# A change to a kernel

A Trainium2 kernel in Tile. Each change is traced through the code before it is run; then its result is given, and at the end why.

## The inputs

From the reference program:

~~~python
D_MODEL = 1024
BATCH = 1
SEQ = 512
DEPTH = 2
EPS = 1e-6
GLA_HEADS = 4
GLA_DK = 128
GLA_DV = 256
GLA_GATE_RANK = 16
GLA_GATE_TAU = 16.0
GLA_CHUNK = 64
GLA_PROJ = GLA_HEADS * (2 * GLA_DK + 2 * GLA_DV) + GLA_GATE_RANK
SWA_HEADS = 16
SWA_KV_HEADS = 4
SWA_GROUP = SWA_HEADS // SWA_KV_HEADS
SWA_HEAD_DIM = 64
SWA_WINDOW = 128
SWA_BLOCK = 128
ROT_DIM = SWA_HEAD_DIM // 4
ROPE_THETA = 500000.0
PEER_HEADS = 8
PEER_N_KEYS = 128
PEER_EXPERTS = PEER_N_KEYS * PEER_N_KEYS
PEER_TOPK = 16
PEER_QDIM = 256
PEER_BLOCK = 128
kernel_name = "yoco_gla_swa_sink_peer_block"
_drawn_inputs = setup_inputs
def setup_inputs(seed: int = 0) -> dict:
    key = jax.random.key(seed)
    ks = jax.random.split(key, 24)
    n_a = DEPTH // 2
    n_b = DEPTH - n_a
    D = D_MODEL
    f32 = jnp.float32
    def nrm(k, shape, scale):
        return jax.random.normal(k, shape, f32) * scale
    positions = (jax.random.randint(ks[2], (BATCH, 1), 0, 4096, dtype=jnp.int32)
                 + jnp.arange(SEQ, dtype=jnp.int32)[None, :])
    return {
        "x": nrm(ks[0], (BATCH, SEQ, D), 1.0),
        "c": nrm(ks[1], (BATCH, D), 1.0),
        "positions": positions,
        "mod_w": nrm(ks[3], (DEPTH, D, 6 * D), 0.5 * D ** -0.5),
        "mod_b": nrm(ks[4], (DEPTH, 6 * D), 0.02),
        "norm_g": 1.0 + nrm(ks[5], (DEPTH, 2, D), 0.02),
        "gla_w_in": nrm(ks[6], (n_a, D, GLA_PROJ), D ** -0.5),
        "gla_w_g2": nrm(ks[7], (n_a, GLA_GATE_RANK, GLA_HEADS * GLA_DK), GLA_GATE_RANK ** -0.5),
        "gla_b_g2": nrm(ks[8], (n_a, GLA_HEADS * GLA_DK), 0.1),
        "gla_norm_g": 1.0 + nrm(ks[9], (n_a, GLA_DV), 0.02),
        "gla_w_out": nrm(ks[10], (n_a, GLA_HEADS * GLA_DV, D), (GLA_HEADS * GLA_DV) ** -0.5),
        "kv_mod_w": nrm(ks[11], (D, 2 * D), 0.5 * D ** -0.5),
        "kv_mod_b": nrm(ks[12], (2 * D,), 0.02),
        "kv_norm_g": 1.0 + nrm(ks[13], (D,), 0.02),
        "kv_w": nrm(ks[14], (D, 2 * SWA_KV_HEADS * SWA_HEAD_DIM), D ** -0.5),
        "swa_w_q": nrm(ks[15], (n_b, D, SWA_HEADS * SWA_HEAD_DIM), D ** -0.5),
        "swa_sinks": nrm(ks[16], (n_b, SWA_HEADS), 0.5),
        "swa_w_out": nrm(ks[17], (n_b, SWA_HEADS * SWA_HEAD_DIM, D), (SWA_HEADS * SWA_HEAD_DIM) ** -0.5),
        "peer_w_q": nrm(ks[18], (DEPTH, D, PEER_HEADS * PEER_QDIM), D ** -0.5),
        "peer_subkeys": nrm(ks[19], (DEPTH, 2, PEER_N_KEYS, PEER_QDIM // 2), (PEER_QDIM // 2) ** -0.5),
        "peer_u": nrm(ks[20], (DEPTH, PEER_EXPERTS, D), D ** -0.5),
        "peer_v": nrm(ks[21], (DEPTH, PEER_EXPERTS, D), PEER_HEADS ** -0.5),
        "final_norm_g": 1.0 + nrm(ks[22], (D,), 0.02),
    }
def setup_inputs(seed=0):
    import zlib
    import numpy as np
    out = dict(_drawn_inputs(seed))
    spreads = {}
    factors = {'norm_g': 3.698,
     'gla_b_g2': 4.578,
     'gla_norm_g': 7.888,
     'kv_mod_b': 8.0,
     'kv_norm_g': 8.0,
     'swa_sinks': 64.0,
     'final_norm_g': 8.078}
    for name, (base, spread) in spreads.items():
        noise = np.random.default_rng([zlib.crc32(name.encode()), seed]).standard_normal(out[name].shape)
        drawn = base * np.exp(spread * noise) if base else spread * noise
        out[name] = __import__('jax').numpy.asarray(drawn.astype(out[name].dtype))
    for name, factor in factors.items():
        out[name] = (out[name] * factor).astype(out[name].dtype)
    return out
~~~

## The kernel

This version passes the check below. Parts that the changes do not touch are left out, as marked.

~~~python
import math
from contextlib import ExitStack, contextmanager
import concourse.bass as bass
import concourse.tile as tile
from concourse import mybir
from concourse.bass import ds, ts
from concourse.masks import make_identity
from concourse._compat import with_exitstack
F32 = mybir.dt.float32
F32R = mybir.dt.float32r
F16 = mybir.dt.float16
I32 = mybir.dt.int32
U32 = mybir.dt.uint32
AF = mybir.ActivationFunctionType
ALU = mybir.AluOpType
AX = mybir.AxisListType
PSUM = bass.MemoryType.PSUM
P = 128
D = 1024
KT = 8
S = 512
NB = 4
EPS = 1e-6
HG = 4
DV = 256
CH = 64
NH = 8
NK = 128
TOPK = 16
NE = NK * NK
ROWS = [16, 8, 5, 4, 3, 2, 2, 2] + [1] * 8
NCAND = sum(ROWS)
STARTS = [sum(ROWS[:a]) for a in range(16)]
TD = 384
NBD = 3
TG = 16
OB = 2
NA = 12
AHEAD = 4
GSC = 2.0 ** 14
PACE = [[1.0] * 16 + [2.25] * 16 + [2.9] * 64 + [3.5] * 32, [1.0] * 16 + [2.0] * 16 + [2.3] * 64 + [2.7] * 32]
@with_exitstack
def kernel_body(ctx, tc, x, c_col, pos, mod_w, mod_b, norm_g, w_in, w_gl, w_g2, b_g2, gla_ng, gla_wo,
# ... lines 44 to 46 left out
    const = ctx.enter_context(tc.tile_pool(name="const", bufs=1))
    mid = ctx.enter_context(tc.tile_pool(name="mid", bufs=1))
    dram = ctx.enter_context(tc.tile_pool(name="dram", bufs=1, space=bass.MemoryType.DRAM))
    psa = ctx.enter_context(tc.tile_pool(name="psa", bufs=1, space=PSUM))
# ... lines 51 to 53 left out
    def prio(base):
        class _Prio:
            def __enter__(self):
                self.save = tc.cur_priority
                tc.cur_priority = marks.get(base, base)
            def __exit__(self, *a):
                marks[base] = tc.cur_priority
                tc.cur_priority = self.save
        return _Prio()
    def cload(ap, shape, name, dt=F32):
        t = const.tile(shape, dt, tag=name, name=name)
        nc.sync.dma_start(t, ap)
        return t
    ident = const.tile([P, P], F32, tag="ident", name="ident")
    make_identity(nc, ident)
    ones1 = const.tile([P, 1], F32, tag="ones1", name="ones1")
    nc.vector.memset(ones1, 1.0)
    epsb = const.tile([P, 1], F32, tag="epsb", name="epsb")
    nc.vector.memset(epsb, EPS)
    starts = const.tile([P, 16, TOPK], F16, tag="starts", name="starts")
    for j in range(16):
        nc.gpsimd.memset(starts[:, j, :], float(STARTS[j]))
    iob = const.tile([P, NK, TG], F16, tag="iob", name="iob")
    nc.gpsimd.iota(iob, [[1, NK], [0, TG]], base=0, channel_multiplier=0, allow_small_or_imprecise_dtypes=True)
    c_sb = cload(c_col, [P, KT], "c_sb")
    cs = const.tile([P, KT], F32, tag="cs", name="cs")
# ... lines 80 to 84 left out
    grow = [dram.tile([1, D], F32, name=f"grow{l}", tag=f"grow{l}") for l in range(2)]
    xs = [dram.tile([P, D], F32, name=f"xs{b}", tag=f"xs{b}") for b in range(NB)]
    def ps_tile(env, kind):
        pool, tag, bufs = env.psum[kind]
        if not isinstance(tag, str):
            pool, tag, bufs = tag[env.turn % len(tag)]
            env.turn += 1
        return pool.tile([P, 512], F32, tag=tag, name=f"ps_{kind}", bufs=bufs)
    def stream_w(env, ap):
        pool, tag, n, bufs = env.w
        r = []
        for kt in range(0, KT, n):
            t = pool.tile([P, n, 512], F32, tag=tag, name="w", bufs=bufs)
            nc.sync.dma_start(t, ap[kt // 4, :, kt % 4:kt % 4 + n, :])
            r.append(t)
        return lambda kt: r[kt // n][:, kt % n, :]
    def gemv(env, w_ap, chunks, b_sb, r):
        def finish(ch, col):
            nc.vector.tensor_tensor(r[:, ts(ch, 4)], col[:, 0:4], b_sb[:, ts(ch, 4)], op=ALU.add)
        pending = None
        for ch in chunks:
            acc = env.tmp.tile([P, 512], F32, tag="gacc", name="gacc", bufs=2)
# ... lines 107 to 118 left out
    def mod_scale(sc, g, name):
        a = const.tile([P, KT], F32, tag=name, name=name)
        nc.vector.scalar_tensor_tensor(a, sc, 1.0, g, op0=ALU.add, op1=ALU.mult)
        return a
    def rstd_of(env, src, n, scr):
        ss = env.small.tile([P, 1], F32, tag="ss", name="ss")
        nc.scalar.activation(scr, src, AF.Square, accum_out=ss)
        sd = env.small.tile([P, 1], F32, tag="sd", name="sd")
        nc.scalar.activation(sd, ss, AF.Sqrt, bias=epsb, scale=1.0 / n)
        r = env.small.tile([P, 1], F32, tag="rs", name="rs")
        nc.vector.reciprocal(r, sd)
        return r
    def modulate_T(env, X, *mods):
        xn = env.big.tile([P, D], F32, tag=env.xn, name="xn")
        r = rstd_of(env, X, D, xn)
        nc.scalar.mul(xn, X, r)
        for half in range(2):
            pt = ps_tile(env, "tr")
            for q in range(4):
                nc.tensor.transpose(pt[:, ts(q, P)], xn[:, ts(half * 4 + q, P)], ident)
            for m, (A, B, hT) in enumerate(mods):
                for q in range(4):
                    kt = half * 4 + q
                    if m:
                        nc.vector.tensor_scalar(hT[:, kt, :], pt[:, ts(q, P)], A[:, kt:kt + 1], B[:, kt:kt + 1],
                                                op0=ALU.mult, op1=ALU.add)
                    else:
                        nc.scalar.activation(hT[:, kt, :], pt[:, ts(q, P)], AF.Identity, bias=B[:, kt:kt + 1],
                                             scale=A[:, kt:kt + 1])
    def transpose8(env, src, dst):
        for half in range(2):
            pt = ps_tile(env, "tr")
            for q in range(4):
                nc.tensor.transpose(pt[:, ts(q, P)], src[:, ts(half * 4 + q, P)], ident)
            nc.scalar.copy(dst[:, ts(half, 4), :], pt.rearrange("p (k t) -> p k t", t=P))
    def bcast_half(env, col, half, dst):
        pt = ps_tile(env, "tr")
        for q in range(4):
            kt = half * 4 + q
            nc.tensor.matmul(pt[:, ts(q, P)], col[:, kt:kt + 1].to_broadcast([P, P]), ident, start=True, stop=True)
        nc.scalar.copy(dst, pt)
    def gated_add(env, X, half, y, gate):
        t = env.tmp.tile([P, 512], F32, tag=env.t2k, name="ga")
        nc.vector.tensor_tensor(t, y, gate, op=ALU.mult)
        nc.vector.tensor_tensor(X[:, ts(half, 512)], X[:, ts(half, 512)], t, op=ALU.add)
    def rope_tables():
        p_sb = cload(pos, [P, NB], "p_sb", I32)
        pf = const.tile([P, NB], F32, tag="pf", name="pf")
        nc.vector.tensor_copy(pf, p_sb)
        inv = const.tile([P, KT], F32, tag="inv", name="inv")
# ... lines 169 to 171 left out
        ang = const.tile([P, NB, 8], F32, tag="ang", name="ang")
# ... lines 173 to 176 left out
        pieces = []
        rest = two_pi
        for lsb in (2.0 ** -4, 2.0 ** -11, 2.0 ** -18):
            v = math.floor(rest / lsb) * lsb
            pieces.append(v)
            rest -= v
        pieces.append(rest)
        k = const.tile([P, NB, 8], F32, tag="kk", name="kk")
        nc.vector.tensor_scalar(k, ang, 1.0 / two_pi, magic, op0=ALU.mult, op1=ALU.add)
        nc.vector.tensor_scalar_add(k, k, -magic)
        for v in pieces:
            nc.vector.scalar_tensor_tensor(ang, k, -v, ang, op0=ALU.mult, op1=ALU.add)
        lim = math.pi * (1 - 2.0 ** -22)
        t = const.tile([P, NB, 8], F32, tag="angt", name="angt")
        nc.vector.tensor_scalar(t, ang, -lim, lim, op0=ALU.max, op1=ALU.min)
        sn = const.tile([P, NB, 8], F32, tag="sn", name="sn")
        nc.scalar.activation(sn, t, AF.Sin)
        c2 = const.tile([P, NB, 8], F32, tag="c2", name="c2")
        nc.vector.tensor_scalar(c2, ang, math.pi / 2, -two_pi, op0=ALU.is_gt, op1=ALU.mult)
        nc.vector.scalar_tensor_tensor(c2, ang, math.pi / 2, c2, op0=ALU.add, op1=ALU.add)
        nc.vector.tensor_scalar(c2, c2, -lim, lim, op0=ALU.max, op1=ALU.min)
        co = const.tile([P, NB, 8], F32, tag="co", name="co")
        nc.scalar.activation(co, c2, AF.Sin)
        return co, sn
    def rope(env, t, nh, b):
        v = t.rearrange("p (h d) -> p h d", d=64)
        x1, x2 = v[:, :, 0:8], v[:, :, 8:16]
        cb = co[:, b, :].unsqueeze(1).to_broadcast([P, nh, 8])
        sb = sn[:, b, :].unsqueeze(1).to_broadcast([P, nh, 8])
        r = [env.small.tile([P, nh, 8], F32, tag=f"rope{i}", name=f"rope{i}", bufs=1) for i in range(4)]
        for o, a, m in ((r[0], x1, cb), (r[1], x2, sb), (r[2], x2, cb), (r[3], x1, sb)):
            nc.vector.tensor_tensor(o, a, m, op=ALU.mult)
        nc.vector.tensor_tensor(x1, r[0], r[1], op=ALU.subtract)
        nc.vector.tensor_tensor(x2, r[2], r[3], op=ALU.add)
    def split_rows(src, H, L, eng=nc.vector):
        nc.scalar.copy(H, src)
        eng.tensor_tensor(L, src, H.bitcast(F32), op=ALU.subtract)
    def split_w(env, ap):
        pool, n, bufs = env.w3
        for kt in range(0, KT, n):
            t = pool.tile([P, n, 512], F32, tag="w3", name="w3", bufs=bufs)
            nc.sync.dma_start(t, ap[kt // 4, :, kt % 4:kt % 4 + n, :])
            H = pool.tile([P, n, 512], F32R, tag="w3H", name="w3H", bufs=bufs)
            L = pool.tile([P, n, 512], F32R, tag="w3L", name="w3L", bufs=bufs)
            split_rows(t, H, L)
            for e in range(n):
                yield kt + e, H[:, e, :], L[:, e, :]
    def mm3k(out, kt, ah, al, bh, bl):
        nc.tensor.matmul(out, ah, bh, start=kt == 0, stop=False)
        nc.tensor.matmul(out, ah, bl, start=False, stop=False)
        nc.tensor.matmul(out, al, bh, start=False, stop=kt == KT - 1)
    def mm3(out, pairs):
        for i, p in enumerate(pairs):
            mm3k(out, i, *p)
    def gla(mod, mod_first, mod_more, finish):
        left = ExitStack()
        gq = left.enter_context(tc.tile_pool(name="gq", bufs=1, reuse_waits="tile"))
        def mm_tile():
            return ps_tile(env, "mm")
        qt = gq.tile([P, HG, S], F32, name="qt")
        kt_ = gq.tile([P, HG, S], F32, name="kt_")
        kd = gq.tile([P, NB, HG, P], F32, name="kd")
        dec = gq.tile([P, HG, S // CH], F32, name="dec")
        V = gq.tile([P, NB, D], F32, name="V")
        SG = gq.tile([P, NB, D], F32, name="SG")
        mask = gq.tile([P, P], U32, name="mask")
        st = gq.tile([P, HG, DV], F32, name="st")
        scT = [gq.tile([P, P], F32, tag=f"scT{i}", name="scT") for i in range(2)]
        ng = gq.tile([P, 2], F32, name="ng")
        nc.sync.dma_start(ng, gla_ng)
        nc.vector.memset(st, 0.0)
        for t in scT:
            nc.vector.memset(t, 0.0)
        with tc.tile_pool(name="gla", bufs=1, reuse_waits="tile") as gp1, \
                tc.tile_pool(name="glaps", bufs=1, space=PSUM, reuse_waits="tile") as gps:
            env = Env()
            env.psum = {"tr": (gps, "tr", 2), "mm": (gps, "mm", 4)}
            env.small, env.big, env.xn = gp1, gp1, "xn"
            env.w3 = (gp1, 2, 2)
            hHg = gp1.tile([P, KT, S], F32R, tag="hHg", name="hHg")
            hLg = gp1.tile([P, KT, S], F32R, tag="hLg", name="hLg")
            xT = V.rearrange("p b d -> p (b d)").rearrange("p (k t) -> p k t", t=S)
            for b in range(NB):
                xt = gp1.tile([P, D], F32, tag="xt", name="xt", bufs=2)
                nc.sync.dma_start(xt, x[ts(b, P), :])
                xn = gp1.tile([P, D], F32, tag="xn", name="xn")
                r = rstd_of(env, xt, D, xn)
# ... lines 264 to 274 left out
            wgl = gp1.tile([P, KT, 16], F32, name="wgl")
            nc.sync.dma_start(wgl, w_gl)
            wglH = gp1.tile([P, KT, 16], F32R, name="wglH")
            wglL = gp1.tile([P, KT, 16], F32R, name="wglL")
            split_rows(wgl, wglH, wglL)
            wg2 = gp1.tile([16, 512], F32, name="wg2")
            nc.sync.dma_start(wg2, w_g2)
            bg2 = gp1.tile([P, HG], F32, name="bg2")
            nc.sync.dma_start(bg2, b_g2)
            seg = gp1.tile([P, S], F32, name="seg")
            nc.vector.memset(seg, 1.0)
            nc.vector.memset(seg.rearrange("p (c t) -> p c t", t=CH)[:, :, 0:1], 0.0)
            maskf = gp1.tile([P, P], F32, name="maskf")
# ... lines 288 to 294 left out
            glT = gp1.tile([16, S], F32, name="glT")
# ... lines 296 to 306 left out
            Z, AZ = (SG[:, 2 * e:2 * e + 2, :].rearrange("p b d -> p (b d)").rearrange("p (h t) -> p h t", t=S)
# ... lines 308 to 315 left out
            for h in range(HG):
# ... lines 317 to 319 left out
                bT = gp1.tile([P, S], F32, name="bT")
# ... lines 321 to 325 left out
                dl = gp1.tile([P, S], F32, name="dl")
# ... lines 327 to 347 left out
        with tc.tile_pool(name="gla2", bufs=1, reuse_waits="tile") as g2, \
                tc.tile_pool(name="glaps2", bufs=1, space=PSUM, reuse_waits="tile") as gps:
# ... lines 350 to 356 left out
            gate = g2.tile([P, D], F32, tag="gate", name="gate")
            for half in range(2):
                bcast_half(env, mod[:, 16:24], half, gate[:, ts(half, 512)])
            for b in range(NB):
                O = g2.tile([P, D], F32, name="O")
                for h in range(HG):
# ... lines 363 to 376 left out
                    scr = g2.tile([P, DV], F32, name="scr")
# ... lines 378 to 380 left out
                oT = g2.tile([P, KT, P], F32, name="oT")
# ... lines 382 to 387 left out
                xt = g2.tile([P, D], F32, tag="xt", name="xt2")
# ... lines 389 to 397 left out
    def topk16(pool, sets, n):
        rest = [pool.tile([P, n], F32, tag=f"s2_{n}", name="s2", bufs=len(sets)) for _ in sets]
        for src, v, i in sets:
            nc.vector.max(v[:, 0:8], src)
        for (src, v, i), s2 in zip(sets, rest):
            nc.vector.match_replace(s2, v[:, 0:8], src, -3.0e38)
        for (src, v, i), s2 in zip(sets, rest):
            nc.vector.max(v[:, 8:16], s2)
        for src, v, i in sets:
            nc.vector.max_index(i[:, 0:8], v[:, 0:8], src)
        for (src, v, i), s2 in zip(sets, rest):
            nc.vector.max_index(i[:, 8:16], v[:, 8:16], s2)
    def lookup(pool, key, codes, table, name):
        eq = pool.tile([P, 16, NH, TOPK], F16, tag="eq", name="eq")
        k4 = key.rearrange("p (h k) -> p h k", k=TOPK).unsqueeze(1).to_broadcast([P, 16, NH, TOPK])
        nc.vector.tensor_tensor(eq, codes.unsqueeze(2).to_broadcast([P, 16, NH, TOPK]), k4, op=ALU.is_equal)
        nc.vector.tensor_tensor(eq, eq, table, op=ALU.mult)
# ... lines 415 to 418 left out
        o = pool.tile([P, NH * TOPK], F32, tag=name, name=name)
# ... lines 420 to 422 left out
    def route(pool, v16, i16):
        v4 = v16.rearrange("p (h two) k -> p h two k", two=2)
        fi = pool.tile([P, 2, TOPK, NH], F16, tag="fi", name="fi")
        nc.vector.tensor_copy(fi, i16.rearrange("p (h two) k -> p two k h", two=2))
        def table(vals):
            tab = pool.tile([P, 16, NH, TOPK], F16, tag="tab", name="tab")
            nc.scalar.copy(tab, vals.unsqueeze(3).to_broadcast([P, 16, NH, TOPK]))
            return tab
# ... lines 431 to 433 left out
        cand = pool.tile([P, NH, NCAND], F32, tag="cand", name="cand")
# ... lines 435 to 442 left out
        cv = pool.tile([P, NH, TOPK], F32, tag="cv", name="cv")
        ci = pool.tile([P, NH, TOPK], U32, tag="ci", name="ci")
        for h4 in range(0, NH, 4):
            topk16(pool, [(cand[:, h, :], cv[:, h, :], ci[:, h, :]) for h in range(h4, h4 + 4)], NCAND)
        cif = pool.tile([P, NH * TOPK], F16, tag="cif", name="cif")
        nc.vector.tensor_copy(cif, ci.rearrange("p h k -> p (h k)"))
        row = pool.tile([P, NH * TOPK], F16, tag="row", name="row")
        nc.vector.tensor_scalar(row, cif, float(STARTS[1]), float(STARTS[1]), op0=ALU.is_ge, op1=ALU.mult)
        for s0, s1 in zip(STARTS[1:7], STARTS[2:8]):
            t = pool.tile([P, NH * TOPK], F16, tag="rowt", name="rowt", bufs=2)
            nc.vector.tensor_scalar(t, cif, float(s1), float(s1 - s0), op0=ALU.is_ge, op1=ALU.mult)
            nc.vector.tensor_tensor(row, row, t, op=ALU.add)
        t = pool.tile([P, NH * TOPK], F16, tag="rowt", name="rowt", bufs=2)
# ... lines 456 to 460 left out
        g = pool.tile([P, NH, TOPK], F32, tag="g", name="g")
        nc.vector.tensor_tensor(g, cv, cv[:, :, 0:1].to_broadcast([P, NH, TOPK]), op=ALU.subtract)
        nc.scalar.activation(g, g, AF.Exp)
        sm = pool.tile([P, NH], F32, tag="sm", name="sm")
        nc.vector.tensor_reduce(sm, g, AX.X, ALU.add)
        rs = pool.tile([P, NH], F32, tag="rsm", name="rsm")
# ... lines 467 to 469 left out
    def route_front(env, l, hT, rp):
        v16 = rp.tile([P, 16, TOPK], F32, tag="v16", name="v16")
        i16 = rp.tile([P, 16, TOPK], U32, tag="i16", name="i16")
        wpool, wtag, _, wbufs = env.w
        for ch in range(4):
            pq = ps_tile(env, "mm")
            for q in range(4):
                w = wpool.tile([P, KT, P], F32, tag=wtag, name="w", bufs=wbufs)
                nc.sync.dma_start(w, peer_wq[l, ch * 4 + q])
                for kt in range(KT):
                    nc.tensor.matmul(pq[:, ts(q, P)], w[:, kt, :], hT[:, kt, :], start=kt == 0, stop=kt == KT - 1)
            qq = env.big.tile([P, 512], F32, tag=env.qq, name="qq")
            nc.scalar.copy(qq, pq)
            psc = ps_tile(env, "sc")
            for q in range(4):
                nc.tensor.matmul(psc[:, ts(q, P)], qq[:, ts(q, P)], sk_sb[l][:, q % 2, :], start=True, stop=True)
            sc = env.tmp.tile([P, 512], F32, tag=env.t2k, name="scg", bufs=env.scb)
            nc.scalar.copy(sc, psc)
            topk16(rp, [(sc[:, ts(q, P)], v16[:, ch * 4 + q, :], i16[:, ch * 4 + q, :]) for q in range(4)], NK)
        return route(rp, v16, i16)
    def route_block(env, l, b, hT, rp):
        g, i1, i2 = route_front(env, l, hT, rp)
        e = b - 1
        pt = ps_tile(env, "tr")
        for q, t in enumerate((i1, i2, g.rearrange("p h k -> p (h k)"))):
            nc.tensor.transpose(pt[:, ts(q, P)], t, ident)
        nc.scalar.copy(i1T[e], pt[:, 0:P])
        nc.scalar.copy(i2T[e], pt[:, P:2 * P])
        gT = rp.tile([P, P], F32, tag="gT", name="gT")
        nc.scalar.mul(gT, pt[:, 2 * P:3 * P], GSC)
        nc.scalar.copy(ghl[e][:, 0, :], gT)
        nc.vector.tensor_tensor(ghl[e][:, 1, :], gT, ghl[e][:, 0, :], op=ALU.subtract)
    def dense(l, yps, obase):
        Y = []
        first = []
        with tc.tile_pool(name="dna", bufs=1, reuse_waits="tile") as da, \
                tc.tile_pool(name="dno", bufs=1, reuse_waits="tile") as do_, \
                tc.tile_pool(name="dns", bufs=1, reuse_waits="tile") as ds_, \
                tc.tile_pool(name="dnb", bufs=1, reuse_waits="tile") as dp, \
                tc.tile_pool(name="dnw", bufs=1, reuse_waits="tile") as dw:
            slots = [(dw if i == 3 else ds_ if i else da).tile([P, 16, TD], F32, tag=f"wg{i}", name=f"wg{i}")
                     for i in range(4)]
            ahead = slots[0]
            def slot(m):
                return slots[(1, 2, 3, 0)[m % 4]]
            def group(qt, t16, base=obase):
                if qt == 0:
                    pm = yps.tile([P, 16, 32], F32, tag=f"y{t16 % (3 if t16 < 16 else 6)}", name="pm0")
                else:
                    pm = psa.tile([P, 16, 32], F32, tag="pm", name="pmb")
                e, s16 = t16 // 8, ts(t16 % 8, 16)
                with prio(base):
                    o2 = do_.tile([P, 32, 16], F16, tag="o2", name="o2")
                    nc.vector.tensor_tensor(o2, iob[:, ts(qt, 32), :],
                                            i2T[e][:, s16].unsqueeze(1).to_broadcast([P, 32, 16]), op=ALU.is_equal)
                    og = do_.tile([P, 2, 32, 16], F16, tag="og", name="og", bufs=OB)
                    nc.vector.tensor_tensor(og, o2.unsqueeze(1).to_broadcast([P, 2, 32, 16]),
                                            ghl[e][:, :, s16].unsqueeze(2).to_broadcast([P, 2, 32, 16]), op=ALU.mult)
                    o1 = do_.tile([P, NK, 16], F16, tag="o1", name="o1", bufs=OB)
                    nc.vector.tensor_tensor(o1, iob, i1T[e][:, s16].unsqueeze(1).to_broadcast([P, NK, 16]),
                                            op=ALU.is_equal)
                for t in range(16):
                    nc.tensor.matmul(pm[:, t, :], o1[:, :, t], og[:, 0, :, t], start=True, stop=False)
                    nc.tensor.matmul(pm[:, t, :], o1[:, :, t], og[:, 1, :, t], start=False, stop=True)
                for e in range(2):
                    nc.scalar.mul(slot(2 * qt + e)[:, :, ts(t16, 16)],
                                  pm[:, :, ts(e, 16)].rearrange("p t i -> p i t"), 1.0 / GSC)
            def halves(own):
                if own:
                    return [da.tile([P, KT, P], F32R, tag=t, name=t) for t in ("UH", "UL")]
                return [dp.tile([P, D], F32R, tag=t, name=t).rearrange("p (k t) -> p k t", t=P) for t in ("VH", "VL")]
            def act(i, out):
                u = da.tile([P, KT, P], F32, tag="uv", name="u", bufs=3)
                nc.sync.dma_start(u, u_t[l, i])
                UH, UL = halves(i % 2 == 0 or not AHEAD <= i < NA)
                split_rows(u, UH, UL, nc.gpsimd if i < NA else nc.vector)
                pa = psa.tile([P, 512], F32, tag="pa", name="pa")
                for n, (uu, hh) in enumerate(((UH, hH), (UH, hL), (UL, hH))):
                    for kt in range(KT):
                        nc.tensor.matmul(pa[:, :TD], uu[:, kt, :], hh[:, kt, :], start=n + kt == 0,
                                         stop=n == 2 and kt == KT - 1)
                nc.scalar.activation(out, pa[:, :TD], AF.Gelu)
            def stage1(i):
                g = dp.tile([P, TD], F32, tag="g", name="g")
                if i < NA:
                    src = ahead[:, i, :]
                else:
                    src = g
                    act(i, g)
                v = da.tile([P, D], F32, tag="uv", name="v", bufs=3)
                nc.sync.dma_start(v, v_t[l, i])
                VH, VL = (t.rearrange("p k t -> p (k t)") for t in halves(i < NA and i % 2))
                split_rows(v, VH, VL)
                first.append(nc.vector.tensor_tensor(g, src, slot(i // 16)[:, i % 16, :], op=ALU.mult))
                WH = dp.tile([P, TD], F32R, tag="WH", name="WH", bufs=2)
                WL = dp.tile([P, TD], F32R, tag="WL", name="WL", bufs=2)
                split_rows(g, WH, WL)
                return VH, VL, WH, WL
            def stage2(i, VH, VL, WH, WL):
                for b in range(NBD):
                    for a, vv in ((WH, VH), (WH, VL), (WL, VH)):
                        for h in range(2):
                            nc.tensor.matmul(Y[b][h], a[:, ts(b, P)], vv[:, ts(h, 512)],
                                             start=i == 0 and a is WH and vv is VH,
                                             stop=i == NK - 1 and a is WL)
            for t in range(TD // 16):
                group(0, t, tc.cur_priority)
            for i in range(NA):
                act(i, ahead[:, i, :])
            Y += [[yps.tile([P, 512], F32, tag=f"y{2 * b + h}", name="Y") for h in range(2)] for b in range(NBD)]
            cur = stage1(0)
            done = 0
            for i in range(NK):
                q = i // 32
                if i % 32 == 0:
                    done = 0
                if q < 3:
                    want = (i - NA + 1) * 24 // (32 - NA) if q == 0 else (i % 32 + 1) * 24 // 32
                    while done < want:
                        group(q + 1, done)
                        done += 1
                nxt = stage1(i + 1) if i + 1 < NK else None
                stage2(i, *cur)
                cur = nxt
        return Y, first
    def dense_end(fp, l, Y, X, after):
        gate = fp.tile([P, D], F32, tag="gate", name="gate")
        nc.sync.dma_start(gate, grow[l].partition_broadcast(P))
        for b in range(NBD):
            nc.sync.dma_start(X[b], xs[b + 1])
        env = Env()
        env.tmp, env.t2k = fp, "t2k"
        for b in range(NBD):
            for h in range(2):
                gated_add(env, X[b], h, Y[b][h], gate[:, ts(h, 512)])
            after(b)
    def preload_sqrt(pool):
        t = pool.tile([P, 1], F32, tag="pre", name="pre")
        nc.scalar.activation(t, epsb, AF.Sqrt)
    def gather_front(env, rp, l, X, hT, gcol, A, B):
        modulate_T(env, X, (A, B, hT))
        ht = mid.tile([P, D], F32, tag="gY", name="htg")
        transpose8(env, hT.rearrange("p k t -> p (k t)"), ht.rearrange("p (k t) -> p k t", t=P))
        for h in range(2):
            gt = env.tmp.tile([P, 512], F32, tag=env.t2k, name="gt")
            bcast_half(env, gcol, h, gt)
            nc.sync.dma_start(grow[l][:, ts(h, 512)], gt[0:1, :])
        return ht
    def gather_sel(env, l, hT, rp):
        g, i1, i2 = route_front(env, l, hT, rp)
        nc.vector.scalar_tensor_tensor(i2, i1, float(NK), i2, op0=ALU.mult, op1=ALU.add)
        if l:
            nc.vector.tensor_scalar_add(i2, i2, float(l * NE))
        ei = mid.tile([P, NH * TOPK], I32, tag="ei", name="ei")
        nc.vector.tensor_copy(ei, i2)
        gk = mid.tile([P, NH * TOPK], F32, tag="gk", name="gk")
        nc.vector.tensor_copy(gk, g.rearrange("p h k -> p (h k)"))
        return ei, gk
    def gather_back(l, at, ht, ei, gk):
        steps = []
        for c, n in enumerate(PACE[l]):
            done = int(sum(PACE[l][:c]) + n)
            steps += [c] * (done - len(steps))
        steps += [NK - 1] * (2 * NH * TOPK - len(steps))
        def row(name):
            return gb.tile([P, D], F32, tag="gw", name=name, bufs=4)
        def fetch(table, i):
            u = row("gu")
            nc.gpsimd.indirect_dma_start(out=u, out_offset=None, in_=table,
                                         in_offset=bass.IndirectOffsetOnAxis(ap=ei[:, i:i + 1], axis=0))
            return u
        a = a0
# ... lines 642 to 647 left out
        y = mid.tile([P, D], F32, tag="gY", name="yg")
# ... lines 649 to 655 left out
        gt = row("gt")
        nc.sync.dma_start(gt, grow[l].partition_broadcast(P))
        X = row("gx")
        nc.sync.dma_start(X, xs[0])
        nc.vector.tensor_tensor(y, y, gt, op=ALU.mult)
        nc.vector.tensor_tensor(y, y, X, op=ALU.add)
# ... lines 662 to 670 left out
    def kv_finish(env, b, pk, KT_out, V_out):
        kk = env.tmp.tile([P, 512], F32, tag=env.t2k, name="kk")
        nc.scalar.copy(kk[:, :256], pk[:, :256])
        nc.scalar.copy(V_out, pk[:, 256:])
        rope(env, kk[:, :256], 4, b)
        pt = ps_tile(env, "tr")
        for i in range(2):
            nc.tensor.transpose(pt[:, ts(i, P)], kk[:, ts(i, P)], ident)
        nc.scalar.copy(KT_out, pt[:, :256].rearrange("p (i t) -> p i t", i=2))
    def swa_core(env, b, kp, Q, kv, oT):
        mts = [b - 1, b] if b else [b]
        W = len(mts) * P
        lo = 2 * P - W
        qT = env.big.tile([P, 4, P], F32, tag=env.qt, name="qTs", bufs=env.qtb)
        pt = ps_tile(env, "tr")
        for q in range(4):
            nc.tensor.transpose(pt[:, ts(q, P)], Q[:, ts(q, P)], ident)
        nc.scalar.copy(qT, pt.rearrange("p (k t) -> p k t", t=P))
        nt = 512 // W
        for i in range(2):
            SC = env.big.tile([P, 4, W], F32, tag=env.sc, name="SC", bufs=env.scs)
            for tp in range(4 // nt):
                pp = ps_tile(env, "pp")
                for e in range(nt):
                    for mi, mt in enumerate(mts):
                        nc.tensor.matmul(pp[:, e * W + mi * P:e * W + (mi + 1) * P],
                                         qT[ts(i, 64), nt * tp + e, :], kv(mt)[0][ts(i, 64), kp, :],
                                         start=True, stop=True)
                nc.vector.scalar_tensor_tensor(SC[:, ts(tp, nt), :], pp.rearrange("p (e m) -> p e m", e=nt),
                                               64 ** -0.5, msk[:, lo:].unsqueeze(1).to_broadcast([P, nt, W]),
                                               op0=ALU.mult, op1=ALU.add)
            sk = snk.rearrange("p (k t i) -> p k i t", t=4, i=2)[:, kp, i, :]
            mx = env.small.tile([P, 4], F32, tag="mx", name="mx", bufs=env.scs)
            nc.vector.tensor_reduce(mx, SC, AX.X, ALU.max)
            nc.vector.tensor_tensor(mx, mx, sk, op=ALU.max)
            es = env.small.tile([P, 4], F32, tag="es", name="es", bufs=env.scs)
            nc.vector.tensor_tensor(es, sk, mx, op=ALU.subtract)
            nc.scalar.activation(es, es, AF.Exp)
            nm = env.small.tile([P, 4], F32, tag="nm", name="nm", bufs=env.scs)
            nc.vector.tensor_scalar_mul(nm, mx, -1.0)
            den = env.small.tile([P, 4], F32, tag="den", name="den", bufs=env.scs)
            for h in range(4):
                nc.scalar.activation(SC[:, h, :], SC[:, h, :], AF.Exp, bias=nm[:, h:h + 1], accum_out=den[:, h:h + 1])
            nc.vector.tensor_tensor(den, den, es, op=ALU.add)
            nc.vector.reciprocal(den, den)
            nc.vector.tensor_tensor(SC, SC, den.unsqueeze(2).to_broadcast([P, 4, W]), op=ALU.mult)
            pT = env.big.tile([P, len(mts), 512], F32, tag=env.pT, name="pT", bufs=env.scs)
            for mi in range(len(mts)):
                pt = ps_tile(env, "tr")
                for j in range(4):
                    nc.tensor.transpose(pt[:, ts(j, P)], SC[:, j, ts(mi, P)], ident)
                nc.scalar.copy(pT[:, mi, :], pt)
            po = ps_tile(env, "po")
            for mi, mt in enumerate(mts):
                nc.tensor.matmul(po[ts(i, 64), :], kv(mt)[1][:, ts(kp * 2 + i, 64)], pT[:, mi, :],
                                 start=mi == 0, stop=mi == len(mts) - 1)
            nc.scalar.copy(oT[ts(i, 64), ts(kp, 4), :], po[ts(i, 64), :].rearrange("p (k t) -> p k t", t=P))
    def g_attn(gp, mod, Ak, Bk, A, B):
        env = genv
        X0 = gp.tile([P, D], F32, tag="gX", name="X0")
        nc.sync.dma_start(X0, xs[0])
        hT = gp.tile([P, KT, P], F32, tag="gB", name="hTk")
        hTq = gp.tile([P, KT, P], F32, tag="gD", name="hTq")
        modulate_T(env, X0, (Ak, Bk, hT), (A, B, hTq))
        w = stream_w(env, kv_w)
        pk = ps_tile(env, "mm")
        for kt in range(KT):
            nc.tensor.matmul(pk, hT[:, kt, :], w(kt), start=kt == 0, stop=kt == KT - 1)
        kv_finish(env, 0, pk, K0, V0)
        Q = gp.tile([P, D], F32, tag="gC", name="Qg")
        for ch in range(2):
            w = stream_w(env, swa_wq[ch])
            pq = ps_tile(env, "mm")
            for kt in range(KT):
                nc.tensor.matmul(pq, hTq[:, kt, :], w(kt), start=kt == 0, stop=kt == KT - 1)
            nc.scalar.copy(Q[:, ts(ch, 512)], pq)
        rope(env, Q, 16, 0)
        oT = gp.tile([P, KT, P], F32, tag="gD", name="oTg")
        for kp in range(2):
            swa_core(env, 0, kp, Q[:, ts(kp, 512)], lambda mt: (K0, V0), oT)
        for ch in range(2):
            gt = gp.tile([P, 512], F32, tag="gate", name="gt1")
            bcast_half(env, mod[:, 16:24], ch, gt)
            w = stream_w(env, swa_wo[ch])
            py = ps_tile(env, "mm")
            for kt in range(KT):
                nc.tensor.matmul(py, oT[:, kt, :], w(kt), start=kt == 0, stop=kt == KT - 1)
            gated_add(env, X0, ch, py, gt)
        nc.sync.dma_start(xs[0], X0)
        return X0
    def peer_h(env, b, X, A, B, hT):
        modulate_T(env, X, (A, B, hT))
        split_rows(hT, hH[:, :, ts(b - 1, P)], hL[:, :, ts(b - 1, P)])
        return hT
    def swa_d(Y, yctx, mod, Ak, Bk, A, B, A4, B4, rbase):
        with ExitStack() as stack, tc.tile_pool(name="sd", bufs=1, reuse_waits="tile") as sp, \
                tc.tile_pool(name="sr", bufs=1, side="right", reuse_waits="tile") as sr:
            env = Env()
            env.tmp, env.t2k, env.small, env.big = sp, "t2k", sp, sp
            env.xn, env.qt, env.sc, env.pT, env.qtb, env.scs = "xn", "qT", "SC", "pT", 3, 4
            KD = [sp.tile([P, 2, P], F32, tag=f"KD{b}", name="KD") for b in range(NBD)]
            VD = [sp.tile([P, 256], F32, tag=f"VD{b}", name="VD") for b in range(NBD)]
            def h4k(name):
                return sp.tile([P, KT, P], F32, tag="h4k", name=name, bufs=6)
            for tag, n, bufs in (("Q", 512, 3), ("qT", 512, 3), ("SC", 1024, 4), ("pT", 1024, 4)):
                sp.tile([P, n], F32, tag=tag, name=tag, bufs=bufs)
            XD = xd_tiles(sp)
            hk = [h4k("hTk") for _ in range(NBD)]
            hq = [h4k("hTq") for _ in range(NBD)]
            env.psum = {"tr": (psa, "pa", 1)}
            preload_sqrt(sp)
            dense_end(sp, 0, Y, XD, lambda b: modulate_T(env, XD[b], (Ak, Bk, hk[b]), (A, B, hq[b])))
            yctx.close()
            sps = stack.enter_context(tc.tile_pool(name="sdps", bufs=1, space=PSUM, reuse_waits="tile"))
            env.psum = {f"m{b}": (sps, f"m{b}", 1) for b in range(NBD)}
            env.psum["pp"] = (None, ((psa, "pa", 1), (psa, "pm", 1)), None)
            late = {"tr": (sps, "tr", 1), "po": env.psum["m1"], "mm": env.psum["m0"]}
            env.w = (sp, "w", 2, 3)
            renv = Env()
            renv.psum = {"mm": (sps, "rA", 1), "sc": (sps, "rT", 1), "tr": env.psum["m2"]}
            renv.tmp, renv.t2k, renv.big, renv.qq, renv.scb = sr, "rsc", sr, "qq", 2
            renv.w = (sr, "w", 2, 3)
            for k in ("m0", "m1", "m2"):
                ps_tile(env, k)
            env.psum |= late
            ps_tile(env, "tr")
            env.psum |= {"tr": (None, ((sps, "tr", 1), (sps, "rT", 1)), None), "po": (sps, "rA", 1)}
            def kv(mt):
                return (K0, V0) if mt == 0 else (KD[mt - 1], VD[mt - 1])
            def project(hTs, ap):
                w = stream_w(env, ap)
                pqs = [ps_tile(env, f"m{b}") for b in range(NBD)]
                for kt in range(KT):
                    for b in range(NBD):
                        nc.tensor.matmul(pqs[b], hTs[b][:, kt, :], w(kt), start=kt == 0, stop=kt == KT - 1)
                return pqs
            for b, pk in enumerate(project(hk, kv_w)):
                kv_finish(env, b + 1, pk, KD[b], VD[b])
            gate = sp.tile([P, D], F32, tag="gate", name="gate1")
            for h in range(2):
# ... lines 811 to 814 left out
                    py = ps_tile(env, "mm")
# ... lines 816 to 825 left out
            for kp in range(2):
                Q = []
                for b, pq in enumerate(project(hq, swa_wq[kp])):
                    Q.append(sp.tile([P, 512], F32, tag="Q", name="Q", bufs=3))
# ... lines 830 to 840 left out
    snk = const.tile([P, 16], F32, tag="snk", name="snk")
    nc.sync.dma_start(snk, sinks.partition_broadcast(P))
    msk = const.tile([P, 2 * P], F32, tag="msk", name="msk")
# ... lines 844 to 848 left out
    m0 = const.tile([P, 48], F32, tag="m0", name="m0")
    m1 = const.tile([P, 48], F32, tag="m1", name="m1")
    mk = const.tile([P, 16], F32, tag="mk", name="mk")
    i1T = [mid.tile([P, P], F16, tag=f"i1T{b}", name="i1T") for b in range(NBD)]
    i2T = [mid.tile([P, P], F16, tag=f"i2T{b}", name="i2T") for b in range(NBD)]
    ghl = [mid.tile([P, 2, P], F16, tag=f"ghl{b}", name="ghl") for b in range(NBD)]
    hH = mid.tile([P, KT, TD], F32R, tag="hH", name="hH")
    hL = mid.tile([P, KT, TD], F32R, tag="hL", name="hL")
    a0 = mid.tile([P, NH * TOPK], F32, tag="a0", name="a0")
    K0 = mid.tile([P, 2, P], F32, tag="K0", name="K0")
    V0 = mid.tile([P, 256], F32, tag="V0", name="V0")
# ... lines 860 to 862 left out
    pro = tc.tile_pool(name="pro", bufs=1, side="right", reuse_waits="tile")
# ... lines 864 to 867 left out
    def mod_first():
        A = const.tile([P, KT], F32, tag="A1", name="A1")
        for e in range(2):
            half = ts(e, 4)
            gemv(penv, mod_w[0], (e, 2 + e), modb_sb[:, 0, :], m0)
            nc.vector.scalar_tensor_tensor(A[:, half], m0[:, 8 + 4 * e:12 + 4 * e], 1.0, ng_sb[:, 0, 0, half], op0=ALU.add,
                                           op1=ALU.mult)
            yield e, A, m0[:, 0:8]
    def mod_more():
        gemv(penv, mod_w[0], range(4, 12), modb_sb[:, 0, :], m0)
        cols["A2"] = mod_scale(m0[:, 32:40], ng_sb[:, 0, 1, :], "A2")
        with prio(R0 + 500_000):
            gemv(penv, kv_mod_w, range(4), kvmb_sb, mk)
            gemv(penv, mod_w[1], range(12), modb_sb[:, 1, :], m1)
            cols["Ak"] = mod_scale(mk[:, 8:16], kvng_sb, "Ak")
            cols["A3"] = mod_scale(m1[:, 8:16], ng_sb[:, 1, 0, :], "A3")
            cols["A4"] = mod_scale(m1[:, 32:40], ng_sb[:, 1, 1, :], "A4")
    gs = []
    def fin0(env, pool, b, xt):
        nc.sync.dma_start(xs[b], xt)
        hT = pool.tile([P, KT, P], F32, tag="hTd", name="hTd", bufs=2)
# ... lines 889 to 904 left out
    gb = ctx.enter_context(tc.tile_pool(name="gb", bufs=1, side="right", reuse_waits="tile"))
# ... lines 906 to 908 left out
    genv.xn, genv.qt, genv.sc, genv.pT, genv.qq = "gA", "gB", "gA", "gate", "gA"
    genv.w, genv.qtb, genv.scb = (gb, "gw", 2, 4), 1, 1
    def ypool():
        return tc.tile_pool(name="dnps", bufs=1, space=PSUM, reuse_waits="tile")
    def xd_tiles(pool):
        return [pool.tile([P, D], F32, tag=f"XD{b}", name="XD") for b in range(NBD)]
    yctx = ExitStack()
    with prio(D0):
        Y, at = dense(0, yctx.enter_context(ypool()), D0 + 500_000)
    with prio(GG):
        gather_back(0, at, *gs[0])
    with prio(G1):
        with tc.tile_pool(name="fill", bufs=1, reuse_waits="tile") as fill, \
                tc.tile_pool(name="gf", bufs=1, reuse_waits="tile") as gf:
            fill.tile([P, 57 * 256], F32, tag="fill", name="fill")
            genv.tmp, genv.t2k, genv.small, genv.big = gf, "t2k", gf, gf
            X0 = g_attn(gf, m1, Ak, mk[:, 0:8], A3, m1[:, 0:8])
            hT = gf.tile([P, KT, P], F32, tag="gB", name="hTg")
# ... lines 927 to 930 left out
    with prio(D1):
        Y, at = dense(1, ctx.enter_context(ypool()), D1 + 500_000)
        with prio(GG):
            gather_back(1, at, *gs[1])
        with tc.tile_pool(name="fe", bufs=1, reuse_waits="tile") as fe:
            XD = xd_tiles(fe)
            fg = fe.tile([P, D], F32, tag="fg", name="fg")
# ... lines 938 to 940 left out
            def final(b):
                o = fe.tile([P, D], F32, tag="fo", name="fo", bufs=2)
                r = rstd_of(env, XD[b], D, o)
                for h in range(2):
                    half = ts(h, 512)
                    nc.vector.scalar_tensor_tensor(o[:, half], XD[b][:, half], r, fg[:, half], op0=ALU.mult,
                                                   op1=ALU.mult)
                    nc.sync.dma_start(out[ts(b + 1, P), half], o[:, half])
# ... lines 949 to 953 left out
    def chunks(w):
        n = w.shape[1] // 512
        return np.ascontiguousarray(w.reshape(2, 4, P, n, 512).transpose(3, 0, 2, 1, 4))
    def col(v):
        return np.ascontiguousarray(np.moveaxis(v.reshape(v.shape[:-1] + (-1, P)), -1, 0))
# ... lines 959 to 995 left out
def kernel(**inputs):
# ... lines 997 to 1000 left out
    for name, a in layouts(inputs).items():
        arrays[f"in_{name}"] = a
        args.append(nc.dram_tensor(f"in_{name}", a.shape, mybir.dt.from_np(a.dtype), kind="ExternalInput").ap())
    args.append(nc.dram_tensor("out_0", (S, D), F32, kind="ExternalOutput").ap())
# ... lines 1005 to 1009 left out
~~~

## The check

Each version is built for the chip and then run in the instruction-level simulator with its race detector on. The run must end, and the outputs must be finite and agree with the reference within bounds. A version can fail by a data race, a semaphore race, a deadlock, NaN or inf, wrong values, a read of memory that it has not written, or a refusal by the build. The simulator fills memory that was never written with NaN and refuses most reads of bytes that still belong to an earlier tile. Tile gives a tile its slot at its first write; tiles of one tag take their slots in the order in which the code first writes them, while other ready work may be reordered; a deadlock over slots is found when the kernel is built.

## Change 1, to the kernel above

~~~diff
--- before.py
+++ after.py
@@ -513,10 +513,6 @@
             def slot(m):
                 return slots[(1, 2, 3, 0)[m % 4]]
             def group(qt, t16, base=obase):
-                if qt == 0:
-                    pm = yps.tile([P, 16, 32], F32, tag=f"y{t16 % (3 if t16 < 16 else 6)}", name="pm0")
-                else:
-                    pm = psa.tile([P, 16, 32], F32, tag="pm", name="pmb")
                 e, s16 = t16 // 8, ts(t16 % 8, 16)
                 with prio(base):
                     o2 = do_.tile([P, 32, 16], F16, tag="o2", name="o2")
@@ -528,12 +524,29 @@
                     o1 = do_.tile([P, NK, 16], F16, tag="o1", name="o1", bufs=OB)
                     nc.vector.tensor_tensor(o1, iob, i1T[e][:, s16].unsqueeze(1).to_broadcast([P, NK, 16]),
                                             op=ALU.is_equal)
-                for t in range(16):
-                    nc.tensor.matmul(pm[:, t, :], o1[:, :, t], og[:, 0, :, t], start=True, stop=False)
-                    nc.tensor.matmul(pm[:, t, :], o1[:, :, t], og[:, 1, :, t], start=False, stop=True)
-                for e in range(2):
-                    nc.scalar.mul(slot(2 * qt + e)[:, :, ts(t16, 16)],
-                                  pm[:, :, ts(e, 16)].rearrange("p t i -> p i t"), 1.0 / GSC)
+                if qt == 0:
+                    pm = yps.tile([P, 16, 32], F32, tag=f"y{t16 % (3 if t16 < 16 else 6)}", name="pm0")
+                    for t in range(16):
+                        nc.tensor.matmul(pm[:, t, :], o1[:, :, t], og[:, 0, :, t], start=True, stop=False)
+                        nc.tensor.matmul(pm[:, t, :], o1[:, :, t], og[:, 1, :, t], start=False, stop=True)
+                    for e in range(2):
+                        nc.scalar.copy(slot(e)[:, :, ts(t16, 16)], pm[:, :, ts(e, 16)].rearrange("p t i -> p i t"))
+                    return
+                for t8 in range(2):
+                    yield
+                    pm = psa.tile([P, 8, 2, 32], F32, tag="pm", name="pmb")
+                    for t in range(8):
+                        nc.tensor.matmul(pm[:, t, :, :], o1[:, :, 8 * t8 + t], og[:, :, :, 8 * t8 + t], start=True, stop=True)
+                    for e in range(2):
+                        nc.vector.tensor_reduce(slot(2 * qt + e)[:, :, ds(16 * t16 + 8 * t8, 8)],
+                                                pm[:, :, :, ts(e, 16)].rearrange("p t n i -> p i t n"), AX.X, ALU.add)
+            def halves_of(qt):
+                for t16 in range(TD // 16):
+                    steps = group(qt, t16)
+                    next(steps)
+                    for _ in range(2):
+                        next(steps, None)
+                        yield
             def halves(own):
                 if own:
                     return [da.tile([P, KT, P], F32R, tag=t, name=t) for t in ("UH", "UL")]
@@ -559,8 +572,9 @@
                 v = da.tile([P, D], F32, tag="uv", name="v", bufs=3)
                 nc.sync.dma_start(v, v_t[l, i])
                 VH, VL = (t.rearrange("p k t -> p (k t)") for t in halves(i < NA and i % 2))
-                split_rows(v, VH, VL)
-                first.append(nc.vector.tensor_tensor(g, src, slot(i // 16)[:, i % 16, :], op=ALU.mult))
+                split_rows(v, VH, VL, nc.gpsimd if i >= NA else nc.vector)
+                first.append(nc.vector.scalar_tensor_tensor(g, src, 1.0 / GSC, slot(i // 16)[:, i % 16, :], op0=ALU.mult,
+                                                            op1=ALU.mult))
                 WH = dp.tile([P, TD], F32R, tag="WH", name="WH", bufs=2)
                 WL = dp.tile([P, TD], F32R, tag="WL", name="WL", bufs=2)
                 split_rows(g, WH, WL)
@@ -573,22 +587,26 @@
                                              start=i == 0 and a is WH and vv is VH,
                                              stop=i == NK - 1 and a is WL)
             for t in range(TD // 16):
-                group(0, t, tc.cur_priority)
+                list(group(0, t, tc.cur_priority))
             for i in range(NA):
                 act(i, ahead[:, i, :])
             Y += [[yps.tile([P, 512], F32, tag=f"y{2 * b + h}", name="Y") for h in range(2)] for b in range(NBD)]
             cur = stage1(0)
-            done = 0
             for i in range(NK):
                 q = i // 32
                 if i % 32 == 0:
                     done = 0
+                    rest = halves_of(q + 1) if q < 3 else None
+                want = 0
                 if q < 3:
-                    want = (i - NA + 1) * 24 // (32 - NA) if q == 0 else (i % 32 + 1) * 24 // 32
-                    while done < want:
-                        group(q + 1, done)
-                        done += 1
+                    want = min(48, (i - NA + 2) * 48 // (32 - NA) if q == 0 else (i % 32 + 2) * 48 // 32)
+                if done < want:
+                    next(rest)
+                    done += 1
                 nxt = stage1(i + 1) if i + 1 < NK else None
+                while done < want:
+                    next(rest)
+                    done += 1
                 stage2(i, *cur)
                 cur = nxt
         return Y, first
@@ -732,30 +750,35 @@
         hT = gp.tile([P, KT, P], F32, tag="gB", name="hTk")
         hTq = gp.tile([P, KT, P], F32, tag="gD", name="hTq")
         modulate_T(env, X0, (Ak, Bk, hT), (A, B, hTq))
-        w = stream_w(env, kv_w)
-        pk = ps_tile(env, "mm")
-        for kt in range(KT):
-            nc.tensor.matmul(pk, hT[:, kt, :], w(kt), start=kt == 0, stop=kt == KT - 1)
-        kv_finish(env, 0, pk, K0, V0)
+        def halves(t, *tags):
+            r = [gp.tile([P, KT, P], F32R, tag=tag, name="half") for tag in tags]
+            split_rows(t, *r)
+            return r
+        def product(hs, ap):
+            pool, tag, n, bufs = env.w
+            pq = ps_tile(env, "mm")
+            for kt in range(0, KT, n):
+                w = pool.tile([P, n, 512], F32, tag=tag, name="w", bufs=bufs)
+                nc.sync.dma_start(w, ap[kt // 4, :, kt % 4:kt % 4 + n, :])
+                for e in range(n):
+                    hl = gp.tile([P, 2, 512], F32R, tag=("eq", "tab")[e], name="whl")
+                    split_rows(w[:, e, :], hl[:, 0, :], hl[:, 1, :])
+                    mm3k(pq, kt + e, hs[0][:, kt + e, :], hs[1][:, kt + e, :], hl[:, 0, :], hl[:, 1, :])
+            return pq
+        kv_finish(env, 0, product(halves(hT, "gC", "gA"), kv_w), K0, V0)
+        hs = halves(hTq, "gB", "gA")
         Q = gp.tile([P, D], F32, tag="gC", name="Qg")
         for ch in range(2):
-            w = stream_w(env, swa_wq[ch])
-            pq = ps_tile(env, "mm")
-            for kt in range(KT):
-                nc.tensor.matmul(pq, hTq[:, kt, :], w(kt), start=kt == 0, stop=kt == KT - 1)
-            nc.scalar.copy(Q[:, ts(ch, 512)], pq)
+            nc.scalar.copy(Q[:, ts(ch, 512)], product(hs, swa_wq[ch]))
         rope(env, Q, 16, 0)
         oT = gp.tile([P, KT, P], F32, tag="gD", name="oTg")
         for kp in range(2):
             swa_core(env, 0, kp, Q[:, ts(kp, 512)], lambda mt: (K0, V0), oT)
+        hs = halves(oT, "gB", "gC")
         for ch in range(2):
             gt = gp.tile([P, 512], F32, tag="gate", name="gt1")
             bcast_half(env, mod[:, 16:24], ch, gt)
-            w = stream_w(env, swa_wo[ch])
-            py = ps_tile(env, "mm")
-            for kt in range(KT):
-                nc.tensor.matmul(py, oT[:, kt, :], w(kt), start=kt == 0, stop=kt == KT - 1)
-            gated_add(env, X0, ch, py, gt)
+            gated_add(env, X0, ch, product(hs, swa_wo[ch]), gt)
         nc.sync.dma_start(xs[0], X0)
         return X0
     def peer_h(env, b, X, A, B, hT):
~~~

### Trace

1. Hunks in order.
   - `group` loses its up-front `pm` tile.
   - `group` becomes a generator. For `qt == 0` it keeps a `[P, 16, 32]` tile in `yps` and evacuates it unscaled. For `qt >= 1` it takes two `[P, 8, 2, 32]` tiles in `psa` tag `pm`, one matmul per token, then `tensor_reduce` into `slot(2 * qt + e)`.
   - `halves_of` drives the generator.
   - `stage1` puts the V low half on `nc.gpsimd` for `i >= NA`, and applies `1.0 / GSC` in a `scalar_tensor_tensor`.
   - The dense loop counts half groups up to 48.
   - `g_attn` replaces three plain products by split ones, using tags `gA`, `gB`, `gC`, `eq`, `tab` of `gf`, and `gw` of `gb`.

2. Generator protocol. In `halves_of`, `next(steps)` runs the one-hot writes and stops at the first `yield`, with t8=0 and no `pm` yet. The first `next(steps, None)` runs the t8=0 matmuls and reduces, then stops at the t8=1 yield. The second runs t8=1 and exhausts the generator, and `None` absorbs the end. That gives two outer yields per t16 and 48 in total for 24 groups. `with prio(base)` opens and closes inside one `next`, so `tc.cur_priority` is not left altered across a yield. For `qt == 0`, `list(group(...))` runs the body up to `return`. Without `list` nothing would be emitted, but it is there.

3. The matmul. `pm[:, t, :, :]` is 64 contiguous fp32. `og[:, :, :, 8 * t8 + t]` is [P,2,32] with steps 512 and 16, and `o1[:, :, 8 * t8 + t]` is [P,128]. Shapes match in F16. The tile is 8*2*32*4 = 2048 bytes, exactly one bank and the same size as the old `pm`. Could `start=True` on each token spoil a neighbour? The Trainium skill's PSUM page says `first_mm` clears bits over the bank but not data. Every matmul here is a complete group writing its own columns, so no accumulation remains open to lose.

4. The reduce. `pm[:, :, :, ts(e, 16)]` rearranged to "p i t n" is [128,16,8,2] with steps 1, 64, 32. `AX.X` sums n, the high and low parts, giving [128,16,8]. The destination is `slot(...)[:, :, ds(16 * t16 + 8 * t8, 8)]`, also [128,16,8]. At t16=23, t8=1 it starts at 368+8=376 and ends at 384=TD. It is one PSUM fp32 input on VectorE with an fp32 SBUF output, which is legal. `ds` is imported, and the pool is called `ds_`, so the name is not shadowed. The bank is shared in turn by PE and VectorE through one tile, so the next `pm` matmul waits on the release after both reduces.

5. Scale. `ghl` carries GSC. Both evacuations are now unscaled, and every slot is consumed only in `stage1` with the factor `1.0 / GSC`. A power of two is exact. For `i >= NA`, output and first input are both `g`, elementwise at identical addresses. `first` still receives a VectorE instruction. How `gather_back` uses it is partly left out, but the engine and position are those of before.

6. Trips for q=0. Group 1 writes slot(2)=slots[3] and slot(3)=slots[0], and slots[0] is `ahead`. Does the earlier start overwrite `ahead` before it is read?
   - i=0: (-10)*48//20 = -24, nothing.
   - i=10: want 0, and `stage1(11)` is emitted, the last reader of `ahead`.
   - i=11: want 48//20 = 2, and the first half goes before `stage1(12)`, which reads `g`.

   The first overwrite comes one trip after the last read is emitted, so the tracked write-after-read edge points the right way. At i=30: 20*48//20 = 48. `stage1(32)`, the first reader of slot(2), is emitted at i=31, after the group is finished.

7. Trips for q=1. At i=32, want 2*48//32 = 3; group 2 writes slot(4)=slots[1] and slot(5)=slots[2]. Their last reader, `stage1(31)`, was emitted at i=30. A middle trip, i=47: 17*48//32 = 25, while reads are in slots[3] and slots[0]. At i=62: 32*48//32 = 48, and `stage1(64)` comes at i=63. At i=63 the `min` holds 48, so no `StopIteration`. For q=2, group 3 writes slots[3] and slots[0] from i=64; their last reader `stage1(63)` came at i=62. For q=3 want=0, so `rest = None` is never advanced.

8. Slot order. `o1` and `og` have two buffers, `o2` one. A group's two halves both finish before the next group's one-hots are emitted. Can `pm` with one buffer block for ever? A reduce needs its own matmuls and the earlier `stage1` reads of the slot it overwrites; the matmuls need earlier one-hot writes and the release of the previous `pm` tile, all emitted before. `stage2(i)` holds VH/VL, which `stage1(i + 1)` awaits, but `stage2(i)` needs nothing of i+1. No cycle appears.

9. GpSimd split of V. The operands `v`, `VH.bitcast(F32)` and `VL` are all SBUF, never PSUM. GpSimd already makes this type of subtract for `u` when i < NA. Each core handles its own 16 partitions, and the source `VH` comes from ScalarE, a cross-engine edge tracked on the tile. `stage2` waits for `VL` likewise. Gathers on the same queue may delay the split. They depend on earlier `at` instructions and on `gw` slots, neither of which requires a later V split in the printed lines.

10. `g_attn` slots, all in `gf` with one buffer.
    - `hTk` in gB, `hTq` in gD, `xn` in gA, freed by its transposes.
    - `halves(hT, "gC", "gA")`: gC is fresh and gA is free after `xn`.
    - After the kv product, `halves(hTq, "gB", "gA")`: gB's `hT` was last read by the first split and gA's low half by the kv matmuls.
    - `Q` takes gC, whose kv high half is finished.
    - `oT` takes gD after `hTq` was split.
    - In `swa_core`, `qT` takes gB and `SC` gA, after both query products.
    - `halves(oT, "gB", "gC")`: `qT` and `Q` were last read inside kp=1.

    Each old tile's last use is emitted before its successor's first write, so no circular wait and no stale read.

11. `product`. With n=2, kt is 0,2,4,6 and e picks `eq` or `tab`. `mm3k(pq, kt + e, ...)` starts at 0 and stops at 7, on the third matmul. Operands are [P,128] and [P,512] F32R, written in full by `split_rows`. `hl` is 2*512*4 = 4096 bytes, while `lookup`'s `eq` and `route`'s `tab` are 16*8*16*2 = 4096 bytes. The call that passes the routing pool after `g_attn` is left out; if it is `gf`, nothing grows, otherwise 8 KiB is added, and the total cannot be formed. The weight tiles come from `gw` with four buffers, two per two k steps at most, with the split as their only reader.

12. Values of the three-product form. Only low-by-low is dropped, as in the `mm3k` products of `gla`. Weights are rounded into H with the remainder in L, so the error stays near fp32 size. `oT` is fully written: both 64-partition halves and both `ts(kp, 4)`. `gt` for ch=1 waits for `gated_add` of ch=0, which does not need it. A flipped near-tie in routing is possible but small.

13. Weighing. No certain fault found. The riskiest new access is the group 1 write into slots[0] at i=11, closed by `stage1(i + 1)` having emitted reader 11 at i=10. The residual risks are the left-out pool arguments and the effect of changed timing or `gf` tag placement on slot scheduling. The forecast is that the version will pass.

Verdict before the run: it passes the check (chance of passing: 83 in 100).

### Result

The version passed the check.

## Why change 1 passed

A near version was refused by the build:

~~~text
AssertionError: tensor_tensor: in0 and in1 cannot both be in PSUM; an instruction reads at most one non-scalar input from PSUM (copy one to SBUF first)
  line 1018, in kernel: kernel_body(tc, *args)
  line 929, in kernel_body: Y, at = dense(0, yctx.enter_context(ypool()), D0 + 500_000)
  line 601, in dense: group(q + 1, done)
  line 547, in group: nc.vector.tensor_tensor(slot(2 * qt + e)[:, :, ds(16 * t16 + 8 * t8, 8)], hi, lo, op=ALU.add)
~~~

From that version to this one (the hunks that bear on the fault; 5 others are left out):

~~~diff
--- before.py
+++ after.py
@@ -540,10 +534,18 @@
                     return
                 for t8 in range(2):
+                    yield
                     pm = psa.tile([P, 8, 2, 32], F32, tag="pm", name="pmb")
                     for t in range(8):
                         nc.tensor.matmul(pm[:, t, :, :], o1[:, :, 8 * t8 + t], og[:, :, :, 8 * t8 + t], start=True, stop=True)
                     for e in range(2):
-                        hi, lo = (pm[:, :, n, ts(e, 16)].rearrange("p t i -> p i t") for n in range(2))
-                        nc.vector.tensor_tensor(slot(2 * qt + e)[:, :, ds(16 * t16 + 8 * t8, 8)], hi, lo, op=ALU.add)
+                        nc.vector.tensor_reduce(slot(2 * qt + e)[:, :, ds(16 * t16 + 8 * t8, 8)],
+                                                pm[:, :, :, ts(e, 16)].rearrange("p t n i -> p i t n"), AX.X, ALU.add)
+            def halves_of(qt):
+                for t16 in range(TD // 16):
+                    steps = group(qt, t16)
+                    next(steps)
+                    for _ in range(2):
+                        next(steps, None)
+                        yield
             def halves(own):
                 if own:
~~~

The decisive place is the sum of the high and low products. One matmul now writes both parts of a token into `pm[:, t, :, :]`, so VectorE must add two ranges of one PSUM tile.

The near version sliced them as `hi, lo` and passed both to `nc.vector.tensor_tensor`. The message refuses exactly that: `in0 and in1 cannot both be in PSUM`. The Trainium skill's PSUM page gives the same rule: at most one tensor input from PSUM, with a second read as zeros and no error on the chip.

This version passes one input, `pm[:, :, :, ts(e, 16)]` rearranged to `p i t n`, to `tensor_reduce` over `AX.X`. The n axis has length 2, so each output is high plus low. Input [128,16,8,2] gives [128,16,8], the shape of the `ds(16 * t16 + 8 * t8, 8)` slice.

Slot reuse also holds. `want` is 0 at i=10, where `stage1(11)` is the last reader of `ahead`, and 2 at i=11, where group 1 first writes `slots[0]`. All 48 halves have been emitted by the end of trip i=30, before `stage1(32)` at i=31.

The other five hunks are left out. The traceback's `group(q + 1, done)` shows that the dense loop also differed, but the message names only the two PSUM inputs.

The trace in hindsight. The forecast was right. Step 4 decided it, with "one PSUM fp32 input on VectorE"; steps 6 and 7 recount correctly for slot reuse. Step 11 is false in "two per two k steps at most": `product` allocates one `gw` tile per two k steps, four per product. The pass settles for this build the doubts about space, slot order and small value changes. Steps 5, 9 and 11 leaned partly on left-out lines: the use of `first`, the gathers, and the pool given to the routing call.

To carry over. When a change merges two PSUM partial results into one tile and moves their sum to VectorE, count the non-scalar PSUM inputs of the adding instruction; one strided input to `tensor_reduce` is legal where two inputs to `tensor_tensor` are not.
